# A change to a kernel

A Trainium2 kernel in raw Bass. Each change is traced through the code before it is run; then its result is given, and at the end why.

## The inputs

From the reference program:

~~~python
D_MODEL = 2048
BATCH = 1
SEQ = 256
DEPTH = 2
DEC_BATCH = 8
DEC_SEQ = 4
PAST_LEN = 2048
PAGE_SIZE = 128
ATTN_WIDTH = D_MODEL // 2
HG_WIDTH = D_MODEL // 4
CONV_WIDTH = D_MODEL // 4
MIX_WIDTH = ATTN_WIDTH + HG_WIDTH + CONV_WIDTH
HEAD_DIM = 64
N_Q_HEADS = ATTN_WIDTH // HEAD_DIM
N_KV_HEADS = N_Q_HEADS // 4
Q_PER_KV = N_Q_HEADS // N_KV_HEADS
KV_WIDTH = N_KV_HEADS * HEAD_DIM
WINDOW = 128
ROPE_THETA = 500000.0
ROT_DIM = HEAD_DIM // 4
ATTN_SCALE = HEAD_DIM ** -0.5
NEG_BIG = -1e30
HG_DV = 128
HG_HEADS = HG_WIDTH // HG_DV
HG_DK = 128
HG_KEY = HG_HEADS * HG_DK
HG_CHUNK = 64
LB_TINY = 1e-30
CONV_K = 3
D_FF = -(-8 * D_MODEL // (3 * 256)) * 256
NORM_EPS = 1e-6
IN_SIZES = (ATTN_WIDTH, KV_WIDTH, KV_WIDTH,
            HG_KEY, HG_KEY, HG_WIDTH, HG_WIDTH,
            CONV_WIDTH, CONV_WIDTH, CONV_WIDTH)
IN_WIDTH = sum(IN_SIZES)
kernel_name = "hymba_swa_hgrn2_shortconv_decode_step"
_drawn_inputs = setup_inputs
def setup_inputs(seed: int = 0) -> dict:
    key = jax.random.key(seed)
    ks = jax.random.split(key, 17)
    f32 = jnp.float32
    win_buf = min(WINDOW, PAST_LEN)
    nrm = lambda k, shape, s: jax.random.normal(k, shape, f32) * s
    return {
        "x_prompt": nrm(ks[0], (BATCH, SEQ, D_MODEL), 1.0),
        "x_sample": nrm(ks[1], (DEC_BATCH, DEC_SEQ, D_MODEL), 1.0),
        "cache_attn_k": nrm(ks[2], (DEPTH, DEC_BATCH, win_buf, N_KV_HEADS, HEAD_DIM), 1.0),
        "cache_attn_v": nrm(ks[3], (DEPTH, DEC_BATCH, win_buf, N_KV_HEADS, HEAD_DIM), 1.0),
        "state_hgrn": nrm(ks[4], (DEPTH, DEC_BATCH, HG_HEADS, HG_DK, HG_DV), 0.5),
        "state_conv": nrm(ks[5], (DEPTH, DEC_BATCH, CONV_K - 1, CONV_WIDTH), 1.0),
        "w_in": nrm(ks[6], (DEPTH, D_MODEL, IN_WIDTH), D_MODEL ** -0.5),
        "attn_sink": nrm(ks[7], (DEPTH, N_Q_HEADS), 1.0),
        "hgrn_lower_bounds": nrm(ks[8], (DEPTH, HG_KEY), 0.1),
        "hgrn_norm": 1.0 + nrm(ks[9], (DEPTH, HG_HEADS, HG_DV), 0.02),
        "conv_w": nrm(ks[10], (DEPTH, CONV_K, CONV_WIDTH), CONV_K ** -0.5),
        "w_out": nrm(ks[11], (DEPTH, MIX_WIDTH, D_MODEL), MIX_WIDTH ** -0.5),
        "norm_mix": 1.0 + nrm(ks[12], (DEPTH, D_MODEL), 0.02),
        "norm_ffn": 1.0 + nrm(ks[13], (DEPTH, D_MODEL), 0.02),
        "w_gate_up": nrm(ks[14], (DEPTH, D_MODEL, 2 * D_FF), D_MODEL ** -0.5),
        "w_down": nrm(ks[15], (DEPTH, D_FF, D_MODEL), D_FF ** -0.5),
        "norm_final": 1.0 + nrm(ks[16], (D_MODEL,), 0.02),
    }
def setup_inputs(seed=0):
    import zlib
    import numpy as np
    out = dict(_drawn_inputs(seed))
    spreads = {}
    factors = {'attn_sink': 2.998, 'hgrn_norm': 6.808, 'norm_ffn': 2.948, 'norm_final': 2.899}
    for name, (base, spread) in spreads.items():
        noise = np.random.default_rng([zlib.crc32(name.encode()), seed]).standard_normal(out[name].shape)
        drawn = base * np.exp(spread * noise) if base else spread * noise
        out[name] = __import__('jax').numpy.asarray(drawn.astype(out[name].dtype))
    for name, factor in factors.items():
        out[name] = (out[name] * factor).astype(out[name].dtype)
    return out
~~~

## The kernel

This version passes the check below. Parts that the changes do not touch are left out, as marked.

~~~python
from contextlib import ExitStack
import concourse.bass as bass
from concourse import mybir
ALU = mybir.AluOpType
ACT = mybir.ActivationFunctionType
AX = mybir.AxisListType
F32 = mybir.dt.float32
F32R = mybir.dt.float32r
P = 128
D_MODEL = 2048
SEQ = 256
DEPTH = 2
DEC_BATCH, DEC_SEQ = 8, 4
SAMP = DEC_BATCH * DEC_SEQ
TOK = SEQ + SAMP
WINDOW = 128
HEAD_DIM = 64
N_Q, N_KV = 16, 4
# ... lines 19 to 22 left out
ROT_DIM, ROPE_THETA = 16, 500000.0
NORM_EPS = 1e-6
LB_TINY = 1e-30
NEG_BIG = -1e30
ATTN_SCALE = HEAD_DIM ** -0.5
# ... lines 28 to 44 left out
FF_PAIRS = FF_TILES // 2
SUB = 2
TWICE = 96
CACHE_PART = 2 * DEPTH * DEC_BATCH // (DEPTH * HG_HEADS)
ROPE_ORDER = (4, 0, 1, 2, 3)
HALVES = [1 << i for i in range(7)]
MASKED = (1, 2, 3, 4)
C_COS, C_SIN, C_ROT, C_ID, C_MASKP, C_HM, C_MC, C_MN, C_SM, C_VM, C_LB = range(11)
C_WIDTH = (TOK, TOK, P, P, 3 * P, P, P, SAMP, SAMP, DEC_BATCH, DEPTH * DEPTH)
C_AT = [sum(C_WIDTH[:i]) for i in range(len(C_WIDTH) + 1)]
P_GAIN, P_LB, P_HN, P_CW, P_SP, P_SS = range(6)
P_WIDTH = ((2 * DEPTH + 1) * KC, DEPTH * HG_HEADS, DEPTH * HG_HEADS, DEPTH * CONV_K * 4, DEPTH * N_Q, DEPTH * N_KV)
P_AT = [sum(P_WIDTH[:i]) for i in range(len(P_WIDTH) + 1)]
class Steps:
    def __init__(self, sem, names):
        self.sem, self.names, self.n = sem, names, 0
        self.start = len(names) + 1
    def step(self, name):
        assert self.names[self.n % len(self.names)] == name, (name, self.names[self.n % len(self.names)])
        self.n += 1
        return 1
    def at(self, trip, name):
        return trip * len(self.names) + (self.names.index(name) + 1 + self.start)
    def last(self, trip, name):
        return trip * len(self.names) + (self.names.index(name) + 2)
    def before(self, trip):
        return trip * len(self.names) + self.start
def build(nc, wstream, x_in, consts, params, conv_buf, kt_cache, v_cache, caches, s_cache,
          y_out, kp_out, vp_out, ks_out, vs_out, caches_out, hp_out, hs_out, cv_out):
    ctx = ExitStack()
    with ctx:
        def sem(name):
            return ctx.enter_context(nc.semaphore(name))
# ... lines 78 to 83 left out
        def sb(name, shape, dt=F32):
            t = nc.alloc_sbuf_tensor_at(name, shape, dt, offset=place[0])
            place[0] += size(shape)
            assert place[0] <= nc.sbuf_usable_end, (name, place[0], nc.sbuf_usable_end)
            return t
        def area(nbytes):
            at = place[0]
            place[0] += nbytes
            assert place[0] <= nc.sbuf_usable_end, (place[0], nc.sbuf_usable_end)
            return [at, at + nbytes]
        def sub(where, name, shape, dt=F32):
            t = nc.alloc_sbuf_tensor_at(name, shape, dt, offset=where[0])
            where[0] += size(shape)
            assert where[0] <= where[1], name
            return t
        cst = sb("cst", [P, C_AT[-1]])
        par = sb("par", [P, P_AT[-1]])
        mean_x = sb("mean_x", [P, P])
        mean_h = sb("mean_h", [P, P])
        eps = sb("eps", [P, 1])
        sel = sb("sel", [P, SAMP])
# ... lines 105 to 110 stand in the diff
        lbt = sb("lbt", [P, 4, DEPTH * HG_HEADS])
        x = sb("x", [P, KC, TOK])
        xh_at = place[0]
        xh = sb("xh", [P, KC, TOK], F32R)
        xl = sb("xl", [P, KC, TOK], F32R)
        mh = sb("mh", [P, 8, TOK], F32R)
        ml = sb("ml", [P, 8, TOK], F32R)
        rstd = sb("rstd", [P, TOK])
        raw = [sb(f"raw{i}", [P, SLAB_K, SLAB_N]) for i in range(RING)]
        whi = [sb(f"whi{i}", [P, SLAB_K, SLAB_N], F32R) for i in range(RING)]
        wlo = [sb(f"wlo{i}", [P, SLAB_K, SLAB_N], F32R) for i in range(RING)]
# ... lines 122 to 137 left out
        temp = area(23 * 1024)
# ... lines 139 to 158 left out
        ATs = sub(t, "ATs", [SAMP, SAMP])
        vst = sub(t, "vst", [P, SEQ + TWICE])
        vk = sub(t, "vk", [P, 4, P])
        vks = sub(t, "vks", [TWICE, 2, P])
        t[0] = max(t[0], temp[0] + 14496)
        s2 = sub(t, "s2", [P, P])
        s0 = sub(t, "s0", [P, DEC_BATCH, P])
        vm = sub(t, "vm", [TWICE, 4, P])
        xs = sub(t, "xs", [P, P])
        ks3 = sub(t, "ks3", [P, 3, SAMP])
        osb = sub(t, "osb", [P, TOK])
        t, u = list(temp), list(tail)
        qg = sub(u, "qg", [P, 4, TOK])
        krg = sub(u, "krg", [P, TOK])
        rs_a = sub(u, "rope_sin", [P, 2, TOK])
        krx = sub(u, "krx", [P, TOK])
        sc = [sub(t, f"sc{i}", [P, 2, 3 * P]) for i in range(2)]
        pT = [sub(t, f"pT{i}", [P, 2, 3 * P]) for i in range(2)]
        over = [[wide[0], wide[0] + size(ah.shape)], [xh_at, xh_at + size(xh.shape)]]
        kct = [sub(o, f"kct{i}", [P, DEC_BATCH, WINDOW]) for i, o in enumerate(over)]
# ... lines 179 to 186 stand in the diff
        asb = sub(t, "asb", [P, 4, SAMP])
        st = [sub(t, f"st{i}", [P, 6, 4]) for i in range(2)]
        sts = sub(t, "sts", [P, 6, 2])
        vst_a = sub(t, "vst_a", [P, TOK])
        rt_a = sub(t, "rope_cos", [P, 2, TOK])
        gp = [ctx.enter_context(nc.psum_tensor(f"gp{i}", [P, 512], F32)) for i in range(4)]
        mb = [ctx.enter_context(nc.psum_tensor(f"mb{i}", [P, 512], F32)) for i in range(4)]
        def const(i):
            return cst[:, C_AT[i]:C_AT[i + 1]]
        cos, sin, rot, ident = const(C_COS), const(C_SIN), const(C_ROT), const(C_ID)
        def strided(view, skip, *dims):
            return bass.AP(view.tensor, view.offset + skip, [view.ap[0], *dims])
# ... lines 199 to 205 left out
        def pcol(i, k):
            return par[:, bass.ds(P_AT[i] + k, 1)]
# ... lines 208 to 210 left out
        ones_set = sem("ones_set")
# ... lines 212 to 232 left out
        ho = Steps(sem("hgrn_opening"), ["k", "q", "f", "qf", "l1"])
        hv = Steps(sem("hgrn_vector"), ["l2", "qz", "l3", "base", "e1", "bs", "e1s", "l4", "e2", "l5", "e3", "l6", "l7", "l8",
                                        "e4", "ssa", "ri", "o1", "o2", "ssb", "ml"])
        hs = Steps(sem("hgrn_sigmoids"), ["sig_f", "sig_nf", "sig_q", "sig_g"])
        ha = Steps(sem("hgrn_scalar"), ["vt", "far", "kt", "X", "hp", "osq", "osb", "root", "mh"])
        hp = Steps(sem("hgrn_gpsimd"), ["vst", "gate", "vm"])
        ht = Steps(sem("hgrn_tensor"), ["base", "L1", "vt", "L2", "L3", "L4", "L5", "L6", "L7", "kt", "X", "hp", "ss", "out",
                                        "norm"])
        masks_made = sem("half_masks_made")
        h_load = sem("hgrn_state_loaded")
        h_store = sem("hgrn_state_stored")
        cvv = Steps(sem("conv_vector"), ["pad", "u", "us", "w0", "w1", "w2", "cm", "cms", "ml"])
        cva = Steps(sem("conv_scalar"), ["buf", "hi"])
        cvp = Steps(sem("conv_gpsimd"), ["new", "stored"])
        c_load = sem("conv_buffer_loaded")
        c_store = sem("conv_buffer_stored")
        av = Steps(sem("attn_vector"), [s for n in ROPE_ORDER for s in (f"sin{n}", f"rot{n}")]
                   + ["sc0", "mx0", "mm0", "nm0", "ds0", "den0", "rec0", "p0"]
                   + ["sc1", "mx1", "mm1", "nm1", "ds1", "den1", "rec1", "p1", "al0"]
                   + ["sc2", "mx2", "mm2", "nm2", "ds2", "den2", "rec2", "p2", "al1"]
# ... lines 253 to 263 stand in the diff
        waits_passed = sem("waits_passed")
        def gates_in(l):
            return l * GROUPS + (HI // 2 + 2)
# ... lines 267 to 277 left out
        def hgrn_stored(eng, l):
            eng.wait_ge(h_store, l * (32 * HG_HEADS) + (32 * HG_HEADS + 32))
            apart(eng)
# ... lines 281 to 299 left out
        def _(a):
            a.dma_start(par[:], params).then_inc(par_loaded, 16)
# ... lines 302 to 306 left out
            def hi(n4, s):
# ... lines 308 to 310 left out
                a.activation(whi[slot][:], raw[slot][:], ACT.Copy).then_inc(hi_ready, 1)
# ... lines 312 to 329 left out
            def hgrn(T, h, l, last):
# ... lines 331 to 335 left out
                a.activation(vks[:, 0, :], mb[2][0:TWICE, 256:384], ACT.Copy).then_inc(ha.sem, ha.step("vt"))
# ... lines 337 to 356 left out
                a.activation(AT[:, 1, :], mb[3][:, 384:512], ACT.Copy).then_inc(ha.sem, ha.step("far"))
                a.activation(vk[:, 2:4, :], two(mb[3][:, 0:256]), ACT.Copy)
                a.activation(vks[:, 1, :], mb[3][0:TWICE, 256:384], ACT.Copy).then_inc(ha.sem, ha.step("kt"))
                a.wait_ge(ht.sem, ht.at(T, "X"))
                a.activation(xs[:], mb[0][:, 384:512], ACT.Copy).then_inc(ha.sem, ha.step("X"))
# ... lines 362 to 365 left out
                a.activation(s2[:], mb[3][:, 0:P], ACT.Copy).then_inc(ha.sem, ha.step("hp"))
# ... lines 367 to 369 left out
                a.activation(osb[:], mb[0][:, 0:TOK], ACT.Copy).then_inc(ha.sem, ha.step("osb"))
# ... lines 371 to 380 left out
                a.dma_start(hp_out[bass.ds(T, 1)].rearrange("o d e -> d (o e)"), s2[:]).then_inc(h_store, 16)
                a.wait_ge(hv.sem, hv.at(T, "ssb"))
                a.dma_start(hs_out[bass.ds(T, 1)].rearrange("o d b e -> d (o b) e"), s0[:]).then_inc(h_store, 16)
                yield
            def conv(T):
# ... lines 386 to 396 left out
                a.activation(ah[:, 0:4, :], pj[:, CB:CB + 4, :], ACT.Copy).then_inc(cva.sem, cva.step("hi"))
                yield
            def attn(T, gg, l):
# ... lines 400 to 403 left out
                def exps(u):
                    a.wait_ge(av.sem, av.at(T, f"ds{u}"))
                    s_, w = st[u % 2], sc[u % 2]
# ... lines 407 to 411 left out
                    a.activation(s_[:, 4, :], s_[:, 2, :], ACT.Exp).then_inc(aa.sem, aa.step(f"es{u}"))
                def turned(u):
                    a.wait_ge(at.sem, at.at(T, f"pt{u}"))
                    for i in range(2):
                        m = a.activation(pT[u % 2][:, i, :], mb[2 + i][:, 0:3 * P], ACT.Copy)
                    m.then_inc(aa.sem, aa.step(f"pT{u}"))
                def out_hi(u):
                    a.wait_ge(at.sem, at.at(T, f"pv{u}"))
                    a.activation(out[:, 4 + u, 0:SEQ], mb[2][:, 0:SEQ], ACT.Copy).then_inc(aa.sem, aa.step(f"ah{u}"))
                yield
                a.wait_ge(av.sem, av.at(T, "rot4"))
                a.activation(krx[0:64, :], krg[64:128, :], ACT.Copy)
# ... lines 424 to 433 stand in the diff
                exps(0)
                a.wait_ge(at.sem, at.at(T, "tv"))
                a.activation(kvt[:], mb[2][:, 0:2 * P].rearrange("p (m e) -> p m e", m=2), ACT.Copy)
                a.activation(vnt[:], mb[3][0:SAMP, 0:P], ACT.Copy).then_inc(aa.sem, aa.step("kvt"))
# ... lines 438 to 443 left out
                    yield
                turned(3)
                yield
# ... lines 447 to 455 stand in the diff
                a.activation(ss[:, 0, :], ss[:, 0, :], ACT.Exp, bias=sts[:, 1, 0:1], accum_out=sts[:, 3, 0:1])
                a.activation(ss[:, 1, :], ss[:, 1, :], ACT.Exp, bias=sts[:, 1, 1:2], accum_out=sts[:, 3, 1:2])
                a.activation(sts[:, 4, :], sts[:, 2, :], ACT.Exp).then_inc(aa.sem, aa.step("ses"))
                yield
                a.wait_ge(at.sem, at.at(T, "pts"))
                a.activation(pts[:], mb[2][:, 0:256].rearrange("p (g r) -> p g r", g=2), ACT.Copy)
                a.activation(ptn[:], mb[2][0:SAMP, 256:512].rearrange("p (g r) -> p g r", g=2), ACT.Copy
                             ).then_inc(aa.sem, aa.step("pts"))
                yield
                a.wait_ge(av.sem, av.at(T, "asb"))
                a.activation(out[:, 4:8, SEQ:TOK], asb[:], ACT.Copy).then_inc(aa.sem, aa.step("sah"))
# ... lines 467 to 473 left out
            def ffn_part(l, n4, g, part):
                def pair(i):
# ... lines 476 to 483 left out
                    apart(a)
                    a.activation(fh[:, bass.ds(2 * i, 2), :], fa[:], ACT.Copy).then_inc(fh_ready, 1)
                if part == 0:
# ... lines 487 to 493 stand in the diff
            a.activation(lbt[:, 2, :], lbt[:, 1, :], ACT.Exp).then_inc(lb_exp, 1)
            for j in range(KC // 2):
                if j % 2 == 0:
                    hi(0, j // 2)
                a.wait_ge(x_loaded[j // 2], 16)
                for c in range(2 * j, 2 * j + 2):
                    m = a.activation(xh[:, c, :], x[:, c, :], ACT.Copy, scale=par[:, P_AT[P_GAIN] + c:P_AT[P_GAIN] + c + 1])
# ... lines 501 to 570 left out
        def _(v):
# ... lines 572 to 600 left out
            def out_proj(bank, tile):
                for c in range(2):
                    m = v.tensor_tensor(pj[:, bass.ds(tile + c, 1), :].rearrange("p o t -> p (o t)"),
                                        gp[2 * bank + c][:, 0:TOK], rstd[:], ALU.mult)
                m.then_inc(group_out, 1)
            def out_add(bank, j):
                for c in range(2):
                    xc = x[:, bass.ds(2 * j + c, 1), :].rearrange("p o t -> p (o t)")
                    m = v.tensor_tensor(xc, gp[2 * bank + c][:, 0:TOK], xc, ALU.add)
                m.then_inc(group_out, 1)
            def half_masks(l):
                for i in MASKED:
                    b = ident.rearrange("p (b j) -> p b j", j=2 * HALVES[i])[:, :, 0:HALVES[i]]
                    m = v.tensor_reduce(half_mask[i][:], b, AX.X, ALU.add)
# ... lines 615 to 623 stand in the diff
                v.wait_ge(hv.sem, hv.last(T, "l8"))
                v.wait_ge(hs.sem, hs.at(T, "sig_nf"))
                v.tensor_scalar(lev_k(0), sig_nf[:], oml[:, bass.ds(T, 1)], None, ALU.mult)
                v.tensor_scalar(lev_k(1)[:, 1:TOK:2], sig_nf[:, 1:TOK:2], oml[:, bass.ds(T, 1)], None, ALU.mult
                                ).then_inc(ho.sem, ho.step("k"))
                v.wait_ge(hs.sem, hs.at(T, "sig_q"))
                v.scalar_tensor_tensor(q[:], pj[:, bass.ds(HQ + h, 1), :].rearrange("p o t -> p (o t)"), HG_SCALE,
                                       sig_q[:], ALU.mult, ALU.mult).then_inc(ho.sem, ho.step("q"))
                v.wait_ge(hs.sem, hs.at(T, "sig_f"))
                v.tensor_scalar(f[:], sig_f[:], oml[:, bass.ds(T, 1)], lbc[:, bass.ds(T, 1)], ALU.mult, ALU.add
# ... lines 634 to 748 left out
            def conv(T):
# ... lines 750 to 753 left out
                v.wait_ge(ap_.sem, ap_.at(T * 2 + 1, "vst"))
# ... lines 755 to 792 left out
            def attn(T, gg, l):
                def rope(n):
# ... lines 795 to 799 left out
                    v.wait_ge(ap_.sem, ap_.at(T, f"cos{n}"))
# ... lines 801 to 806 left out
                v.wait_ge(ap_.sem, ap_.before(T))
# ... lines 808 to 811 left out
                def scores(u):
# ... lines 813 to 820 left out
                    v.tensor_reduce(s_[:, 0, 2:4], w[:, :, P:3 * P], AX.X, ALU.max).then_inc(av.sem, av.step(f"mx{u}"))
                    sink = par[:, bass.ds(P_AT[P_SP] + T * 8, 8)][:, 2 * u:2 * u + 2].unsqueeze(1).to_broadcast([P, 2, 2])
# ... lines 823 to 825 left out
                    v.tensor_tensor(both(5), both(0), sink, ALU.max).then_inc(av.sem, av.step(f"mm{u}"))
                    v.wait_ge(av.sem, av.at(T, f"mm{u}"))
                    v.tensor_scalar(s_[:, 1, :], s_[:, 5, :], -1.0, None, ALU.mult).then_inc(av.sem, av.step(f"nm{u}"))
                    v.wait_ge(av.sem, av.at(T, f"nm{u}"))
                    v.tensor_tensor(both(2), both(1), sink, ALU.add).then_inc(av.sem, av.step(f"ds{u}"))
                def probs(u):
                    s_, w = st[u % 2], sc[u % 2]
                    v.wait_ge(aa.sem, aa.at(T, f"es{u}"))
                    v.tensor_tensor(s_[:, 0, :], s_[:, 3, :], s_[:, 4, :], ALU.add).then_inc(av.sem, av.step(f"den{u}"))
# ... lines 835 to 842 left out
                def out_lo(u):
                    v.wait_ge(aa.sem, aa.at(T, f"ah{u}"))
# ... lines 845 to 865 left out
                yield
                yield
                out_lo(3)
# ... lines 869 to 890 stand in the diff
                v.wait_ge(av.sem, av.at(T, "sden"))
                v.reciprocal(sts[:, 5, :], sts[:, 0, :]).then_inc(av.sem, av.step("srec"))
                v.wait_ge(av.sem, av.at(T, "srec"))
                v.tensor_tensor(ss[:], ss[:], sts[:, 5, :].unsqueeze(2).to_broadcast([P, 2, WINDOW + SAMP]), ALU.mult
# ... lines 895 to 897 left out
                v.wait_ge(at.sem, at.at(T, "pvs"))
                for g in range(2):
                    for half in range(2):
                        rows = mb[1][64 * g:64 * g + 64, 0:P].rearrange("p (b i t) -> p i b t", b=DEC_BATCH, i=4)
                        for c in range(2):
                            m = v.tensor_copy(asb[64 * half:64 * half + 64, 2 * g + c, :]
                                              .rearrange("p (b t) -> p b t", t=DEC_SEQ), rows[:, 2 * c + half, :, :])
                m.then_inc(av.sem, av.step("asb"))
                v.wait_ge(aa.sem, aa.at(T, "sah"))
# ... lines 907 to 909 left out
            def ffn_part(l, n4, part, pair0):
                def one(i):
                    m4 = n4 + i * 2
                    pair = l * FF_PAIRS + i + pair0
# ... lines 914 to 922 left out
                    v.wait_ge(gw_steps, pair * 2 + 2)
# ... lines 924 to 926 left out
                    v.wait_ge(fh_ready, pair + 1)
# ... lines 928 to 971 left out
            for l in range(DEPTH):
# ... lines 973 to 988 left out
                    lower_bounds()
                else:
                    in_groups(0)
# ... lines 992 to 998 stand in the diff
                group(n4 + 6, 2, 2)
                used(n4 + 6, 4)
                out_proj(0, 12)
# ... lines 1002 to 1061 left out
            for c in range(KC):
                col = P_AT[P_GAIN] + 2 * DEPTH * KC + c
                m = v.scalar_tensor_tensor(x[:, c, :], x[:, c, :], par[:, col:col + 1], rstd[:], ALU.mult, ALU.mult)
                if c % 4 == 3:
                    m.then_inc(y_ready, 1)
        @block.gpsimd
        def _(e):
            e.memset(mean_x[:], 1.0 / D_MODEL).then_inc(ones_set, 1)
# ... lines 1070 to 1075 stand in the diff
            PER = 1 + KC
            def squares_start(tn):
                e.memset(acc2[:], 0.0).then_inc(sq_new, 1)
            def squares(tn, j):
                xs = x[:, bass.ds(2 * j, 2), :] if not isinstance(j, int) else x[:, 2 * j:2 * j + 2, :]
# ... lines 1081 to 1083 left out
                e.tensor_tensor(acc2[:], acc2[:], sq2[:], ALU.add).then_inc(sq_new, 1)
                e.wait_ge(sq_new, tn * PER + 2 * j + 3)
            def hgrn(T, h, l):
# ... lines 1087 to 1089 left out
                e.tensor_copy(vst[:, 0:TOK], pj[:, bass.ds(HI + h, 1), :].rearrange("p o t -> p (o t)"))
                e.tensor_copy(vst[:, TOK:].rearrange("p (i t) -> p i t", i=2),
                              pj[:, bass.ds(HI + h, 1), SEQ:TOK].to_broadcast([P, 2, SAMP])
                              ).then_inc(hp.sem, hp.step("vst"))
                e.wait_ge(h_store, T * 32 + 32)
                apart(e)
                rows = bass.ds(T * CACHE_PART, CACHE_PART)
                e.dma_start(caches_out[rows], caches[rows, DEC_SEQ:, :]).then_inc(cache_moved, 16)
                e.dma_start(s0[:], s_cache[bass.ds(T, 1)].rearrange("o d b e -> d (o b) e")).then_inc(h_load, 16)
# ... lines 1099 to 1104 left out
                e.wait_ge(ht.sem, ht.last(T, "ss"))
                apart(e)
                e.tensor_tensor(vm[:], vks[:, 0:1, :].to_broadcast([TWICE, 4, P]),
                                own[:].unsqueeze(2).to_broadcast([TWICE, 4, P]), ALU.mult).then_inc(hp.sem, hp.step("vm"))
            def conv(T):
                e.wait_ge(at.sem, at.at(T * 2 + 1, "R3"))
                e.wait_ge(ap_.sem, ap_.at(T * 2 + 1, "vst"))
                apart(e)
                e.dma_start(cbuf[:], conv_buf[bass.ds(T, 1)].rearrange("o p c j -> p (o c) j")).then_inc(c_load, 16)
# ... lines 1114 to 1121 left out
                e.dma_start(cv_out[bass.ds(T, 1)].rearrange("o p c j -> p (o c) j"), cnew[:]).then_inc(c_store, 16)
                e.wait_ge(c_store, T * 16 + 16)
                e.sem_inc(cvp.sem, cvp.step("stored"))
            def attn(T, gg, l):
                if gg == 0:
# ... lines 1127 to 1130 left out
                e.wait_ge(aa.sem, aa.before(T))
                apart(e)
                for k, n in enumerate(ROPE_ORDER):
                    if k >= 2:
                        e.wait_ge(av.sem, av.at(T, f"rot{ROPE_ORDER[k - 2]}"))
                    tile = 4 * gg + Q0 + n if n < 4 else gg + KV
                    apart(e)
                    e.tensor_tensor(rt_a[:, k % 2, :], pj[:, bass.ds(tile, 1), :].rearrange("p o t -> p (o t)"), cos,
# ... lines 1139 to 1144 stand in the diff
                    e.wait_ge(group_out, l * GROUPS + (IN_GROUPS + 2))
                    apart(e)
                e.dma_start(kct[gg][:], kt_cache[bass.ds(T, 1)].rearrange("o p b s -> p (o b) s")).then_inc(a_load[0], 16)
                e.dma_start(vct[gg][:], v_cache[bass.ds(T, 1)].rearrange("o s b d -> s (o b) d")).then_inc(a_load[1], 16)
                for src, prompt, sample in ((krg, kp_out, ks_out), (vst_a, vp_out, vs_out)):
                    e.wait_ge(ap_.sem, ap_.at(T, "vst"))
                    apart(e)
                    e.dma_start(prompt[bass.ds(T, 1)].rearrange("o p t -> p (o t)"), src[:, SEQ - WINDOW:SEQ]
                                ).then_inc(a_store, 16)
                    e.dma_start(sample_rows(sample, T), src[:, SEQ:TOK]).then_inc(a_store, 16)
                if gg == 1:
                    conv(l)
                e.wait_ge(a_store, T * 64 + 64)
                e.sem_inc(ap_.sem, ap_.step("stored"))
            def sample_rows(sample, T):
                return sample[bass.ds(T, 1)].rearrange("o p t -> p (o t)")
            squares_start(0)
            e.wait_ge(sq_new, 1)
            for c in range(4):
                e.wait_ge(x_loaded[c], 16)
            e.dma_start(cst[:], consts).then_inc(const_loaded, 16)
            for j in range(KC // 2):
# ... lines 1167 to 1169 left out
                e.tensor_tensor(acc2[:], acc2[:], (sq2, gs)[j % 2][:], ALU.add).then_inc(sq_added, 1)
            e.wait_ge(sq_added, KC // 2)
            e.sem_inc(sq_new, KC)
            for l in range(DEPTH):
# ... lines 1174 to 1180 stand in the diff
                    attn(l * 2 + gg, gg, l)
                g = l * GROUPS + (IN_GROUPS + OUT_GROUPS)
                e.wait_ge(aa.sem, aa.before(l * 2 + 2))
                e.wait_ge(av.sem, av.before(l * 2 + 2))
# ... lines 1185 to 1194 left out
                for part in range(2):
                    with e.Fori(0, FF_PART[part] // 2) as i:
                        pair = l * FF_PAIRS + i + pair0
                        e.wait_ge(sig_ready, pair + 1)
                        e.tensor_tensor(gw[:], gb[:], gs[:], ALU.mult).then_inc(gw_steps, 1)
                        e.wait_ge(gw_steps, pair * 2 + 1)
                        e.tensor_tensor(gw[:], gw[:], rstd[:].unsqueeze(1).to_broadcast([P, 2, TOK]), ALU.mult
# ... lines 1202 to 1215 left out
        def _(t):
# ... lines 1217 to 1219 left out
            def group(n4, s0, m, g, bank, mov, fill=None, halves=True):
                t.wait_ge(group_out, g + 1)
                for s in range(m):
# ... lines 1223 to 1225 left out
                    for c in range(2):
                        out = gp[2 * bank + c][:, 0:TOK]
                        for k in range(SLAB_K):
# ... lines 1229 to 1234 left out
                            mm = t.matmul(out, w_lo, mv_hi, start=False, stop=last)
                        if c == 1:
                            mm.then_inc(slab_used, 1)
# ... lines 1238 to 1264 left out
            def hgrn(T, h, l):
                yield
                def pairs(i, bank, at_):
                    for m_ in range(2):
                        cols = slice(m_ * P, (m_ + 1) * P)
                        mm = t.matmul(mb[bank][:, at_ + m_ * P:at_ + (m_ + 1) * P], lev_k(i)[:, cols], lev_q(i)[:, cols],
# ... lines 1271 to 1274 left out
                for r in range(2):
                    for m_ in range(2):
                        cols = slice(m_ * P, (m_ + 1) * P)
                        mm = t.matmul(mb[0][:, (2 * r + m_) * P:(2 * r + m_ + 1) * P], lev_k(r)[:, cols], q[:, cols],
                                      start=True, stop=True)
                mm.then_inc(ht.sem, ht.step("base"))
# ... lines 1281 to 1288 left out
                t.wait_ge(hp.sem, hp.at(T, "vst"))
# ... lines 1290 to 1292 left out
                t.transpose(mb[2][0:TWICE, 256:384], vst[:, SEQ:SEQ + TWICE], ident).then_inc(ht.sem, ht.step("vt"))
# ... lines 1294 to 1325 left out
                for b in range(DEC_BATCH):
                    rows = slice(32 * (b % 4), 32 * (b % 4) + 32)
                    mm = t.matmul(mb[0][rows, 384:512], qz[:, b, :], s0[:, b, :], start=(b < 4), stop=(b >= 4))
                mm.then_inc(ht.sem, ht.step("X"))
# ... lines 1330 to 1336 left out
                for i in range(2):
                    rows = slice(64 * i, 64 * i + SAMP)
                    mm = t.matmul(mb[1 + i][:], vks[rows, 1, :], vm[rows].rearrange("p b e -> p (b e)"),
                                  start=True, stop=True)
                mm.then_inc(ht.sem, ht.step("ss"))
                yield
                t.wait_ge(ha.sem, ha.at(T, "X"))
# ... lines 1344 to 1346 left out
                mm = t.matmul(mb[0][:, SEQ:TOK], xs[:], sel[:], start=False, stop=True)
                mm.then_inc(ht.sem, ht.step("out"))
# ... lines 1349 to 1353 left out
            def attn(T, gg, l):
# ... lines 1355 to 1359 left out
                t.wait_ge(aa.sem, aa.before(T))
# ... lines 1361 to 1364 left out
                def score(u):
                    t.wait_ge(av.sem, av.at(T, f"sc{u - 1}" if u else "rot3"))
                    if u == 0:
                        t.wait_ge(aa.sem, aa.at(T, "krx"))
                    for m_ in range(2):
                        for i in range(2):
                            rows = slice(64 * i, 64 * i + 64)
                            keys = krg if i == u // 2 else krx
                            mm = t.matmul(mb[i][:, m_ * P:(2 * m_ + 1) * P], qg[rows, u, m_ * P:(m_ + 1) * P],
                                          keys[rows, 0:(m_ + 1) * P], start=True, stop=True)
                    mm.then_inc(at.sem, at.step(f"sc{u}"))
                def turn(u):
                    if u:
                        t.wait_ge(av.sem, av.at(T, f"al{u - 1}"))
                    else:
                        t.wait_ge(aa.sem, aa.at(T, "kvt"))
                    t.wait_ge(av.sem, av.at(T, f"p{u}"))
                    for i in range(2):
                        for c in range(3):
                            mm = t.transpose(mb[2 + i][:, c * P:(c + 1) * P], sc[u % 2][:, i, c * P:(c + 1) * P], ident)
                    mm.then_inc(at.sem, at.step(f"pt{u}"))
                def values(u):
                    t.wait_ge(aa.sem, aa.at(T, f"pT{u}"))
                    for m_ in range(2):
                        for i in range(2):
                            kv, rows = slice(64 * (u // 2), 64 * (u // 2) + 64), slice(64 * i, 64 * i + 64)
                            mm = t.matmul(mb[2][rows, m_ * P:SEQ], kvt[:, m_, kv], pT[u % 2][:, i, 2 * m_ * P:(2 + m_) * P],
                                          start=(m_ == 0), stop=(m_ == 1))
                    mm.then_inc(at.sem, at.step(f"pv{u}"))
# ... lines 1394 to 1396 left out
                t.wait_ge(av.sem, av.at(T, f"sin{ROPE_ORDER[0]}"))
                partners(ROPE_ORDER[4])
# ... lines 1399 to 1401 left out
                t.wait_ge(ap_.sem, ap_.at(T, "vst"))
                for m_ in range(2):
                    t.transpose(mb[2][:, m_ * P:(m_ + 1) * P], vst_a[:, m_ * P:(m_ + 1) * P], ident)
                t.transpose(mb[3][0:SAMP, 0:P], vst_a[:, SEQ:TOK], ident).then_inc(at.sem, at.step("tv"))
# ... lines 1406 to 1412 left out
                turn(3)
                yield
                values(3)
# ... lines 1416 to 1458 stand in the diff
                xin = from_x(l * 2)
                if l == 0:
                    def late():
# ... lines 1462 to 1532 left out
def constants():
    import numpy as np
    c = np.zeros((P, C_AT[-1]), np.float32)
    def at(i):
        return c[:, C_AT[i]:C_AT[i + 1]]
    half = ROT_DIM // 2
# ... lines 1539 to 1551 left out
    own = np.where(i[None, :] <= i[:, None], 0.0, NEG_BIG)
# ... lines 1553 to 1563 left out
def weight_stream(w_in, w_out, w_gate_up, w_down):
# ... lines 1565 to 1570 left out
    for l in range(DEPTH):
        at = l * SLABS
# ... lines 1573 to 1580 left out
        rows = w_out[l].reshape(4, D_MODEL // 4, D_MODEL)
# ... lines 1582 to 1592 left out
def kernel(**inputs):
# ... lines 1594 to 1601 left out
    sink = a["attn_sink"]
    rows = np.broadcast_to(sink.reshape(DEPTH, 1, N_KV, 4, 1), (DEPTH, DEC_BATCH, N_KV, 4, DEC_SEQ))
# ... lines 1604 to 1648 left out
~~~

## The check

Each version is built for the chip and then run in the instruction-level simulator with its race detector on. The run must end, and the outputs must be finite and agree with the reference within bounds. A version can fail by a data race, a semaphore race, a deadlock, NaN or inf, wrong values, a read of memory that it has not written, or a refusal by the build. The simulator fills memory that was never written with NaN and refuses most reads of bytes that still belong to an earlier tile.

## Change 1, to the kernel above

~~~diff
--- before.py
+++ after.py
@@ -105,6 +105,9 @@
         own = sb("own", [TWICE, 4])
         qz = sb("qz", [P, DEC_BATCH, SAMP])
         half_mask = {i: sb(f"half_mask{i}", [P, P // (2 * HALVES[i])]) for i in MASKED}
+        new_mask = sb("new_mask", [P, 3, SAMP // 2])
+        sink_s = sb("sink_s", [P, 2 * DEPTH])
+        kv_row = sb("kv_row", [P, 2])
         one_col = sb("one_col", [P, 2])
         oml = sb("oml", [P, DEPTH * HG_HEADS])
         lbc = sb("lbc", [P, DEPTH * HG_HEADS])
@@ -179,8 +182,9 @@
         vct = [sub(o, f"vct{i}", [P, DEC_BATCH, P]) for i, o in enumerate(over)]
         kvt = sub(t, "kvt", [P, 2, P])
         vnt = sub(t, "vnt", [SAMP, P])
-        qs = sub(t, "qs", [P, DEC_BATCH, 4, DEC_SEQ])
-        sst = sub(t, "sst", [P, 2, P])
+        qs = sub(t, "qs", [P, DEC_BATCH, 2 * 4 * DEC_SEQ])
+        assert t[0] <= temp[0] + 15360
+        t[0] = temp[0] + 15360
         ss = sub(t, "ss", [P, 2, WINDOW + SAMP])
         pts = sub(t, "pts", [P, 2, P])
         ptn = sub(t, "ptn", [SAMP, 2, P])
@@ -253,11 +257,11 @@
                    + ["sc3", "mx3", "mm3", "nm3", "ds3", "den3", "rec3", "p3", "al2", "al3"]
                    + ["ssn", "smx", "smm", "snm", "sds", "sden", "srec", "sp", "asb", "sal"])
         aa = Steps(sem("attn_scalar"), ["krx", "qs", "es0", "kvt", "pT0", "es1", "ah0", "pT1", "es2", "ah1", "pT2", "es3", "ah2",
-                                        "pT3", "ah3", "sst", "ses", "pts", "sah"])
-        ap_ = Steps(sem("attn_gpsimd"), [f"cos{n}" for n in ROPE_ORDER] + ["vst", "stored"])
+                                        "pT3", "ah3", "ses", "pts", "sah"])
+        ap_ = Steps(sem("attn_gpsimd"), [f"cos{n}" for n in ROPE_ORDER] + ["vst", "qs0", "stored"])
         at = Steps(sem("attn_tensor"), [f"R{n}" for n in ROPE_ORDER]
                    + ["sc0", "tv", "sc1", "pt0", "pv0", "sc2", "pt1", "pv1", "sc3", "pt2", "pv2", "pt3", "pv3"]
-                   + ["st", "ss", "pts", "pvs"])
+                   + ["st", "pts", "pvs"])
         a_load = [sem("kt_cache_loaded"), sem("v_cache_loaded")]
         a_store = sem("attn_stored")
         cache_moved = sem("cache_moved")
@@ -424,10 +428,12 @@
                 a.activation(krx[64:128, :], krg[0:64, :], ACT.Copy).then_inc(aa.sem, aa.step("krx"))
                 yield
                 a.wait_ge(av.sem, av.at(T, "rot3"))
+                a.wait_ge(ap_.sem, ap_.at(T, "qs0"))
                 for g in range(2):
                     for i in range(4):
                         half = 64 * (i % 2)
-                        m = a.activation(qs[64 * g:64 * g + 64, :, i, :], qg[half:half + 64, 2 * g + i // 2, SEQ:TOK]
+                        at_ = 16 * g + DEC_SEQ * i
+                        m = a.activation(qs[64 * g:64 * g + 64, :, at_:at_ + DEC_SEQ], qg[half:half + 64, 2 * g + i // 2, SEQ:TOK]
                                          .rearrange("p (b t) -> p b t", t=DEC_SEQ), ACT.Copy)
                 m.then_inc(aa.sem, aa.step("qs"))
                 yield
@@ -447,9 +453,6 @@
                 out_hi(3)
                 if gg == 0:
                     hgrn_stored(a, l)
-                a.wait_ge(at.sem, at.at(T, "st"))
-                a.activation(sst[:, 0, :], mb[0][:, 0:P], ACT.Copy)
-                a.activation(sst[:, 1, :], mb[1][:, 0:P], ACT.Copy).then_inc(aa.sem, aa.step("sst"))
                 yield
                 yield
                 a.wait_ge(av.sem, av.at(T, "sds"))
@@ -487,7 +490,7 @@
                     pair(0)
                 with a.Fori(1 - part, FF_PART[part] // 2) as i:
                     pair(i)
-            a.wait_ge(ones_set, 5)
+            a.wait_ge(ones_set, 6)
             a.activation(one_col[:, 1:2], eps[:], ACT.Copy)
             a.wait_ge(par_loaded, 16)
             a.wait_ge(lb_steps, 2 * DEPTH)
@@ -615,9 +618,20 @@
                 if l == 0:
                     v.tensor_reduce(sel[:], ident.rearrange("p (g t) -> p t g", t=SAMP), AX.X, ALU.add)
                     for i in range(2):
-                        m = v.tensor_copy(own[64 * i:64 * i + SAMP, :], const(C_VM)[0:SAMP, 4 * i:4 * i + 4])
+                        v.tensor_copy(own[64 * i:64 * i + SAMP, :], const(C_VM)[0:SAMP, 4 * i:4 * i + 4])
+                    pair = const(C_MN).rearrange("p (g k j) -> p g k j", k=2, j=DEC_SEQ)
+                    v.tensor_tensor(new_mask[:, 1, :].rearrange("p (g j) -> p g j", j=DEC_SEQ), pair[:, :, 0, :],
+                                    pair[:, :, 1, :], ALU.max)
+                    for k in range(2):
+                        m = v.tensor_reduce(kv_row[:, k:k + 1], pair[:, :, k, DEC_SEQ - 1], AX.X, ALU.max)
+                    m.then_inc(masks_made, 1)
+                    v.wait_ge(masks_made, 1)
+                    sinks = par[:, P_AT[P_SS]:P_AT[P_SS] + 4 * DEPTH].rearrange("p (t k) -> p t k", k=2)
+                    v.tensor_scalar(sink_s[:], sinks[:, :, 0], kv_row[:, 0:1], None, ALU.add).then_inc(masks_made, 1)
+                    v.wait_ge(masks_made, 2)
+                    m = v.scalar_tensor_tensor(sink_s[:], sinks[:, :, 1], kv_row[:, 1:2], sink_s[:], ALU.add, ALU.max)
                 m.then_inc(masks_made, 1)
-                v.wait_ge(masks_made, l + 1)
+                v.wait_ge(masks_made, l + 3)
                 apart(v)
             def opening(T, h):
                 v.wait_ge(ht.sem, ht.last(T, "L7"))
@@ -869,22 +883,22 @@
                 yield
                 if gg == 0:
                     hgrn_stored(v, l)
-                v.wait_ge(at.sem, at.at(T, "ss"))
-                for g in range(2):
-                    v.scalar_tensor_tensor(ss[:, g, 0:WINDOW], mb[0][:, 256 + g * P:256 + (g + 1) * P], ATTN_SCALE,
-                                           const(C_MC), ALU.mult, ALU.add)
-                    m = v.scalar_tensor_tensor(ss[:, g, WINDOW:], mb[g][:, P:P + SAMP],
-                                               ATTN_SCALE, const(C_MN), ALU.mult, ALU.add)
+                v.wait_ge(at.sem, at.at(T, "st"))
+                v.scalar_tensor_tensor(ss[:, :, 0:WINDOW], mb[0][:, 0:2 * P].rearrange("p (r s) -> p r s", r=2), ATTN_SCALE,
+                                       const(C_MC).unsqueeze(1).to_broadcast([P, 2, WINDOW]), ALU.mult, ALU.add)
+                for r in range(2):
+                    m = v.scalar_tensor_tensor(ss[:, r, WINDOW:], mb[0][:, 2 * P + r * SAMP:2 * P + (r + 1) * SAMP],
+                                               ATTN_SCALE, new_mask[:, 1 - r:3 - r, :].rearrange("p b j -> p (b j)"),
+                                               ALU.mult, ALU.add)
                 m.then_inc(av.sem, av.step("ssn"))
                 v.wait_ge(av.sem, av.at(T, "ssn"))
                 v.tensor_reduce(sts[:, 0, :], ss[:], AX.X, ALU.max).then_inc(av.sem, av.step("smx"))
                 v.wait_ge(av.sem, av.at(T, "smx"))
-                sink = par[:, bass.ds(P_AT[P_SS] + T * 2, 2)]
-                v.tensor_tensor(sts[:, 5, :], sts[:, 0, :], sink, ALU.max).then_inc(av.sem, av.step("smm"))
+                v.tensor_scalar(sts[:, 5, :], sts[:, 0, :], sink_s[:, T:T + 1], None, ALU.max).then_inc(av.sem, av.step("smm"))
                 v.wait_ge(av.sem, av.at(T, "smm"))
                 v.tensor_scalar(sts[:, 1, :], sts[:, 5, :], -1.0, None, ALU.mult).then_inc(av.sem, av.step("snm"))
                 v.wait_ge(av.sem, av.at(T, "snm"))
-                v.tensor_tensor(sts[:, 2, :], sts[:, 1, :], sink, ALU.add).then_inc(av.sem, av.step("sds"))
+                v.tensor_scalar(sts[:, 2, :], sts[:, 1, :], sink_s[:, T:T + 1], None, ALU.add).then_inc(av.sem, av.step("sds"))
                 yield
                 v.wait_ge(aa.sem, aa.at(T, "ses"))
                 v.tensor_tensor(sts[:, 0, :], sts[:, 3, :], sts[:, 4, :], ALU.add).then_inc(av.sem, av.step("sden"))
@@ -992,7 +1006,7 @@
                 with v.Fori(1, 3) as i:
                     in_groups(i)
                 v.wait_ge(const_loaded, 16)
-                v.wait_ge(ones_set, 5)
+                v.wait_ge(ones_set, 6)
                 half_masks(l)
                 group(n4 + 6, 0, 2)
                 opening(l * HG_HEADS, 0)
@@ -1070,6 +1084,7 @@
             e.memset(mean_h[:], 1.0 / HG_D).then_inc(ones_set, 1)
             e.memset(eps[:], NORM_EPS).then_inc(ones_set, 1)
             e.memset(own[:], 0.0).then_inc(ones_set, 1)
+            e.memset(new_mask[:], NEG_BIG).then_inc(ones_set, 1)
             e.memset(qz[:], 0.0).then_inc(ones_set, 1)
             for s in (hp, cvp, ap_):
                 e.sem_inc(s.sem, s.start)
@@ -1139,6 +1154,9 @@
                                     ALU.mult).then_inc(ap_.sem, ap_.step(f"cos{n}"))
                 e.tensor_copy(vst_a[:], pj[:, bass.ds(gg + (KV + 2), 1), :].rearrange("p o t -> p (o t)")
                               ).then_inc(ap_.sem, ap_.step("vst"))
+                if gg == 0:
+                    hgrn_stored(e, l)
+                e.memset(qs[:], 0.0).then_inc(ap_.sem, ap_.step("qs0"))
                 e.wait_ge(av.sem, av.at(T, f"rot{ROPE_ORDER[-1]}"))
                 apart(e)
                 if gg == 1:
@@ -1174,7 +1192,7 @@
                 e.wait_ge(root_ready, l * 2 + 1)
                 apart(e)
                 e.wait_ge(const_loaded, 16)
-                e.wait_ge(masks_made, l + 1)
+                e.wait_ge(masks_made, l + 3)
                 with e.Fori(0, HG_HEADS) as h:
                     hgrn(l * HG_HEADS + h, h, l)
                 for gg in range(2):
@@ -1416,43 +1434,41 @@
                 t.wait_ge(av.sem, av.at(T, "sc3"))
                 t.wait_ge(a_load[0], T * 16 + 16)
                 t.wait_ge(aa.sem, aa.at(T, "qs"))
-                for b in range(DEC_BATCH):
-                    for g in range(2):
-                        rows = slice(64 * g, 64 * g + 64)
-                        t.matmul(mb[g][:, 16 * b:16 * b + 16], kct[gg][rows, b, :],
-                                 qs[rows, b, :, :].rearrange("p i t -> p (i t)"), start=True, stop=True)
-                for g in range(2):
-                    rows = slice(64 * g, 64 * g + 64)
-                    mm = t.matmul(mb[g][:, P:P + SAMP],
-                                  qs[rows, :, :, :].rearrange("p b i t -> p (b i t)"), krg[rows, SEQ:TOK],
-                                  start=True, stop=True)
+                for r in range(2):
+                    for keys in (kct[gg], None):
+                        for g in range(4):
+                            b, rows = 4 * r + g, slice(32 * g, 32 * g + 32)
+                            if keys is not None:
+                                t.matmul(mb[0][rows, r * P:(r + 1) * P], qs[:, b, :], keys[:, b, :], start=True, stop=True)
+                            else:
+                                at_ = 2 * P + r * SAMP
+                                mm = t.matmul(mb[0][rows, at_:at_ + SAMP], qs[:, b, :], krg[:, SEQ:TOK],
+                                              start=True, stop=True)
                 mm.then_inc(at.sem, at.step("st"))
                 yield
-                t.wait_ge(aa.sem, aa.at(T, "sst"))
-                for g in range(2):
-                    mm = t.transpose(mb[0][:, 256 + g * P:256 + (g + 1) * P], sst[:, g, :], ident)
-                mm.then_inc(at.sem, at.step("ss"))
                 yield
                 yield
                 t.wait_ge(av.sem, av.at(T, "sp"))
-                for g in range(2):
-                    t.transpose(mb[2][:, g * P:(g + 1) * P], ss[:, g, 0:WINDOW], ident)
-                    mm = t.transpose(mb[2][0:SAMP, 256 + g * P:256 + (g + 1) * P], ss[:, g, WINDOW:], ident)
+                for r in range(2):
+                    t.transpose(mb[2][:, r * P:(r + 1) * P], ss[:, r, 0:WINDOW], ident)
+                    mm = t.transpose(mb[2][0:SAMP, 256 + r * P:256 + (r + 1) * P], ss[:, r, WINDOW:], ident)
                 mm.then_inc(at.sem, at.step("pts"))
                 yield
                 t.wait_ge(aa.sem, aa.at(T, "pts"))
                 t.wait_ge(a_load[1], T * 16 + 16)
                 for g in range(2):
                     rows = slice(64 * g, 64 * g + 64)
-                    t.matmul(mb[1][rows, 0:P], vnt[:, rows], ptn[:, g, :], start=True, stop=False)
+                    t.matmul(mb[1][rows, 0:P], vnt[:, rows],
+                             ptn[:].rearrange("s r (b j) -> s (r b) j", b=4)[:, :, 16 * g:16 * g + 16],
+                             start=True, stop=False)
                 for b in range(DEC_BATCH):
                     for g in range(2):
                         rows = slice(64 * g, 64 * g + 64)
                         mm = t.matmul(mb[1][rows, 16 * b:16 * b + 16], vct[gg][:, b, rows],
-                                      pts[:, g, 16 * b:16 * b + 16], start=False, stop=(b == DEC_BATCH - 1))
+                                      pts[:, b // 4, 32 * (b % 4) + 16 * g:32 * (b % 4) + 16 * g + 16], start=False, stop=(b == DEC_BATCH - 1))
                 mm.then_inc(at.sem, at.step("pvs"))
                 yield
-            t.wait_ge(ones_set, 5)
+            t.wait_ge(ones_set, 6)
             for l in range(DEPTH):
                 n4 = l * (SLABS // RING)
                 g = l * GROUPS
~~~

### Trace

1. The hunks, in the diff's order.
   - SBUF gains `new_mask` [128,3,16], `sink_s` [128,4] and `kv_row` [128,2].
   - `qs` becomes [128,8,32]; `sst` goes; `t[0]` is pinned to `temp[0] + 15360`.
   - Step lists lose "sst" (scalar) and "ss" (tensor) and gain "qs0" (gpsimd).
   - Scalar waits for "qs0" and writes `qs` at columns `16*g + 4*i`; the `sst` copies go.
   - `ones_set` waits go from 5 to 6 on scalar, vector and tensor.
   - `half_masks` builds `new_mask`, `kv_row` and `sink_s`; `masks_made` waits become `l + 3`.
   - Vector reads the sample scores straight from `mb[0]` and uses `sink_s`.
   - Gpsimd clears `new_mask` once and `qs` in every trip.
   - Tensor writes scores into 32-row pieces of `mb[0]`; probability transposes and value products are re-indexed.

2. Space in `temp`. `sc` takes 2 x 3072 = 6144 bytes and `pT` another 6144, giving 12288. `kvt` adds 1024 and `vnt` 512, so `qs` starts at 13824 and its 1024 bytes end at 14848. The assertion against 15360 holds. The old layout reached 13824 + 512 + 1024 = 15360, so `ss` stays put. The permanent buffers grow by 216 bytes before padding, which is small.

3. Does `qs` now lie on another tile? HGRN's `s2` starts no lower than 14496, so `qs` can cover bytes of it. `s2` is the source of a store on `h_store`. For gg = 0 gpsimd runs `hgrn_stored(e, l)` before `e.memset(qs[:], 0.0)`, waiting at l = 0 for 160 and at l = 1 for 288, all four heads' stores. The last store is issued after "ssb", past the products that read `vks` and `vm`. Scalar waits for "qs0" before its writes. The overlap is ordered.

4. Could the memset overtake the previous trip's reads of `qs`? At T = 1 gpsimd passes `aa.before(1)` first, the count after "sah" of T = 0. "sah" follows "asb", "pvs" and the earlier score products on the in-order PE. T = 2 and T = 3 repeat this. Closed.

5. Does the added gpsimd wait form a cycle? HGRN's stores are issued by scalar before its generator's last yield and need "ssb" and "hp", not attention. Attention's `sc0` begins at the base of `temp`, over HGRN's own buffers. The lines that drive the generators are left out; nothing printed puts a store behind "qs0".

6. Counters. `ones_set` receives `mean_x`, `mean_h`, `eps`, `own`, `new_mask`, `qz`: six. The vector passes 6 before `half_masks(0)`, so the NEG_BIG fill is complete before slice 1 is overwritten. `masks_made` reaches 1 after `kv_row`, 2 after the first `sink_s`, 3 after the second, and 4 at l = 1; `l + 3` gives 3 and 4. "ss" and "sst" leave both their lists and their uses. Each same-engine read of a fresh result has its wait.

7. The score products. For r = 1, g = 2: b = 6, rows 64 to 95, columns 128 to 255 for cached keys and 288 to 319 for new ones. `qs[:, 6, :]` is [128,32] and `kct[gg][:, 6, :]` is [128,128], so the output is [32,128]. Row 16*kv + 4*i + t holds one KV head's queries, and the zeroed other half removes the other head's contribution. Each product is `start=True, stop=True`. The Trainium skill's PSUM page says that `first_mm` clears bits, not data, over bank x quadrant, so finished columns survive. "sc3" on the vector precedes all of this, so no reader still holds `mb[0]`.

8. Mask for new tokens. Old score rows ran p = 16b + 4i + t and columns ran 4b' + t'. Row p of `C_MN` thus opens block p // 16 = 2*(p // 32) + k. The max over k in `pair` opens block p // 32 for t' <= t, which is the new b % 4. For r = 0 the slice is `1:3` (mask, then NEG_BIG), for r = 1 it is `0:2` (NEG_BIG, then mask). `C_MC` depends on rows through t = p % 4, unchanged. This mask is right.

9. Which KV head does a row belong to? `kv_row[:, k]` should be 0 for k = (p // 16) % 2 and NEG_BIG for the other. The code reduces `pair[:, :, k, DEC_SEQ - 1]`, that is j = 3, over g. Here j is the key's position within the four new tokens: the score columns come from `krg[:, SEQ:TOK]`, ordered (b, t). Is key 3 open to every query? A causal decode step lets query t see t' <= t. The builder lines for `C_MN` are left out, but causality among the four new tokens fixes this column.
   - Row 3 (b = 0, i = 0, t = 3): `pair[3, 0, 0, 3]` = 0, so `kv_row[3]` = (0, -1e30). Correct.
   - Row 0 (t = 0): `pair[0, 0, 0, 3]` = -1e30 and the other three blocks are -1e30. `kv_row[0]` = (-1e30, -1e30).
   - Row 50 (t = 2): p // 16 = 3, g = 1, k = 1; key 3 exceeds 2, so both columns are -1e30 again.
   Only j = 0 is open to all four t; j = 3 is open to a quarter of the rows.

10. Following it. For rows with t = 0, 1, 2, `sink_s` becomes max(sink0 - 1e30, sink1 - 1e30), about -1e30. "smm" then yields the plain score maximum. "sds" yields -max - 1e30, whose exponential in `sts[:, 4, :]` is 0. "sden" adds 0, so the sink is missing from the softmax denominator. Everything stays finite. `attn_sink` is drawn with spread 2.998, so many sinks are several units and take a large share of the weight over at most about 130 keys. Three of four sample tokens get attention outputs too large for those heads, in both layers, and the error goes on into `y_out` and layer 1's new caches.

11. Remaining places. `sinks[:, :, 0]` picks `T*2` and `[:, :, 1]` picks `T*2 + 1`, as the old `ds(T * 2, 2)` did; sinks vary by row only through i = (p // 4) % 4, valid in the new order. `ptn` merges (r b) with strides 128 and 32 into 8 blocks of stride 32; with 16 columns each it fills 128 output columns at 16b. `pts[:, b // 4, 32*(b % 4) + 16*g : +16]` matches row 32*(b % 4) + 16*kv. `asb` reads (b, i, t) from `mb[1]` as before. A vector wait for `par` before `sinks` would sit in left-out lines.

12. Weighing. The buffer overlap, counters and re-indexing close. The j = 3 column in `kv_row` deletes the sink for t = 0 to 2 on every schedule, without NaN. The forecast is a run that ends normally with sample outputs outside the bounds.

Verdict before the run: it gives wrong values (chance of passing: 5 in 100).

### Result

The version failed with a semaphore race.

~~~text
SemaphoreRace: Pool (I-6536) increments semaphore 147:attn_gpsimd from 16 to 17 and is not ordered after Activation (I-669)'s wait for it >= 16, which can be met by Pool (I-6522) (incremented it to 16) and also by this update: on hardware the wait may pass after either.
~~~

## Trying a fix

With eight names, `start` is 9; at T = 0 "vst" is 15, "qs0" 16 and "stored" 17. Pool I-6522 is thus the added `e.memset(qs[:], 0.0)`, I-669 Scalar's added "qs0" wait, and I-6536 `e.sem_inc(ap_.sem, ap_.step("stored"))`. That increment is issued without Pool's memset being known complete: Pool's store loop waits only for "vst", and its DMAs do not depend on `qs`. So 17 is ordered neither after Scalar's wait nor after the increment it counted. The added memset step set this off. Pool must wait for "qs0" before "stored"; raising the loop's wait does so and still covers "vst". No other printed `sem_inc` has the slip. Separately, step 9's `kv_row` fault is real: key 0, not key 3, is open to every query.

~~~diff
--- before.py
+++ after.py
@@ -624,5 +624,5 @@
                                     pair[:, :, 1, :], ALU.max)
                     for k in range(2):
-                        m = v.tensor_reduce(kv_row[:, k:k + 1], pair[:, :, k, DEC_SEQ - 1], AX.X, ALU.max)
+                        m = v.tensor_reduce(kv_row[:, k:k + 1], pair[:, :, k, 0], AX.X, ALU.max)
                     m.then_inc(masks_made, 1)
                     v.wait_ge(masks_made, 1)
@@ -1166,5 +1166,5 @@
                 e.dma_start(vct[gg][:], v_cache[bass.ds(T, 1)].rearrange("o s b d -> s (o b) d")).then_inc(a_load[1], 16)
                 for src, prompt, sample in ((krg, kp_out, ks_out), (vst_a, vp_out, vs_out)):
-                    e.wait_ge(ap_.sem, ap_.at(T, "vst"))
+                    e.wait_ge(ap_.sem, ap_.at(T, "qs0"))
                     apart(e)
                     e.dma_start(prompt[bass.ds(T, 1)].rearrange("o p t -> p (o t)"), src[:, SEQ - WINDOW:SEQ]
~~~

Pool now sees 16 before it can add 17, so "stored" follows the increment that Scalar counted, in every trip. The memset already stands earlier on Pool, so the wait adds no cycle, and no count or space total changes. With key 0, `kv_row` is 0 for the row's own head at every t. The remaining risk is another fault behind the race, such as the larger `qs` over tiles whose lines are left out, or a missed `ones_set` count. Chance of passing: 84 in 100.

The patched version passed the check.

The run confirms that the race is gone; the patched version was not run on a chip. Raising the loop's wait cures the race. It also orders the `krg` and `vst_a` stores after the memset, which the rule does not ask for; the same wait just before "stored" would order that increment too, though no run tried it. "Pool must wait for "qs0"" is too strong: an order of "stored" after Scalar's wait would also meet the rule. "`kv_row` fault is real" is unproven: it guesses at left-out lines that build `C_MN`, and no run tested that hunk alone.

## Why change 1 failed

An increment that a wait did not count is safe when it is ordered after the wait, or after the increments that the wait counted. This is a settled rule of the race detector. In the kernel before the change "stored" followed "vst" directly, and Pool itself waits for "vst" before the stores.

On a chip, the Trainium skill's PSUM page says semaphore instructions wait only for dispatch of earlier engine work. An early "stored" could therefore supply the count of 16 while the memset still runs, and zeros could then overwrite queries. The intervening DMA wait makes this improbable, and it was not run.

The trace in hindsight. Step 6 was incomplete. It recounted `ones_set` and `masks_made` and checked the removed names, but not `["vst", "qs0", "stored"]`. Step 3 took "qs0" as a sound guard without asking which later increment could meet the same wait. Reading Pool's lines from the memset to `e.sem_inc(ap_.sem, ap_.step("stored"))` would have shown that the printed lines wait on `ap_` there for no count above that of "vst"; the wait in `conv` at gg = 1 names the same count.

Steps 9 and 10 named lost sinks as certain. They presumed which entries of `C_MN` are open and treated the size of the error as settled. No printed line fixes that constant, and the patched version changed the index together with the wait, so its pass does not show that the old index failed. Step 12 had no ground for certainty here. It was also false in saying that the counters close and in forecasting a run that ends normally.

The sums in steps 2, 3 and 6 recount correctly.

To carry over. When a step is inserted into a counted semaphore and something waits for it, check every increment that this wait does not count, a bare `sem_inc` included. For a `wait_ge` it is enough that each is ordered after the wait, or after the increments that the wait counted.
